# A change to a kernel

A Trainium2 kernel in raw Bass. Each change is traced through the code before it is run; then its result is given, and at the end why.

## The inputs

From the reference program:

~~~python
D_MODEL = 1024
BATCH = 1
SEQ = 256
DEPTH = 2
DEC_BATCH = 8
DEC_SEQ = 1
PAST_LEN = 1024
PAGE_SIZE = 128
N_META = 16
N_EVEN = (DEPTH + 1) // 2
N_ODD = DEPTH // 2
CHUNK = 128
RET_HEADS = 4
RET_DK = 64
RET_DV = 128
S5_WIDTH = 512
S5_GROUP = 16
S5_GROUPS = S5_WIDTH // S5_GROUP
S5_STATE = 64
RWKV_HEAD = 64
RWKV_WIDTH = 512
RWKV_HEADS = RWKV_WIDTH // RWKV_HEAD
LORA_W = 64
LORA_A = 64
LORA_G = 128
RWKV_PROJ = 3 * RWKV_WIDTH + LORA_W + LORA_A + LORA_G
RWKV_GN_EPS = 64e-5
MLA_HEADS = 8
Q_LORA = 384
KV_LORA = 256
QK_NOPE = 64
QK_ROPE = 32
V_HEAD = 64
MLA_WIDTH = MLA_HEADS * V_HEAD
MLA_SCALE = (QK_NOPE + QK_ROPE) ** -0.5
ROPE_THETA = 10000.0
N_EGROUPS = 4
E_PER_GROUP = 4
N_EXPERTS = N_EGROUPS * E_PER_GROUP
FINE_TOPK = 2
D_EXPERT = 256
DN_ALPHA = (2 * DEPTH) ** 0.25
DN_BETA = (8 * DEPTH) ** -0.25
EVEN_IN = 2 * RET_HEADS * RET_DK + 2 * RET_HEADS * RET_DV + S5_WIDTH
EVEN_OUT = RET_HEADS * RET_DV + S5_WIDTH
ODD_OUT = RWKV_WIDTH + MLA_WIDTH
~~~

The reference program's inputs, by name, type and shape:

~~~text
x_prompt: float32 [1, 256, 1024]
x_sample: float32 [8, 1, 1024]
state_ret: float32 [1, 8, 4, 64, 128]
state_s5_re: float32 [1, 8, 32, 64]
state_s5_im: float32 [1, 8, 32, 64]
state_wkv: float32 [1, 8, 8, 64, 64]
state_shift: float32 [1, 8, 1792]
cache_kv: float32 [80, 1, 128, 256]
cache_krope: float32 [80, 1, 128, 32]
page_table: int32 [8, 8]
meta_tokens: float32 [16, 1024]
ev_w_in: float32 [1, 1024, 2048]
ret_gn_g: float32 [1, 512]
ret_gn_b: float32 [1, 512]
s5_a_re: float32 [1, 32, 64]
s5_a_im: float32 [1, 32, 64]
s5_log_dt: float32 [1, 32]
s5_b_re: float32 [1, 32, 64, 16]
s5_b_im: float32 [1, 32, 64, 16]
s5_c_re: float32 [1, 32, 16, 64]
s5_c_im: float32 [1, 32, 16, 64]
s5_d: float32 [1, 512]
s5_w_glu: float32 [1, 512, 512]
s5_b_glu: float32 [1, 512]
ev_w_out: float32 [1, 1024, 1024]
od_w_in: float32 [1, 1024, 2464]
rwkv_mu: float32 [1, 1792]
rwkv_w0: float32 [1, 512]
rwkv_w2: float32 [1, 64, 512]
rwkv_a0: float32 [1, 512]
rwkv_a2: float32 [1, 64, 512]
rwkv_g2: float32 [1, 128, 512]
rwkv_k_k: float32 [1, 512]
rwkv_k_a: float32 [1, 512]
rwkv_r_k: float32 [1, 8, 64]
rwkv_gn_g: float32 [1, 512]
rwkv_gn_b: float32 [1, 512]
mla_q_norm: float32 [1, 384]
mla_w_qb: float32 [1, 384, 768]
mla_kv_norm: float32 [1, 256]
mla_w_uk: float32 [1, 256, 8, 64]
mla_w_uv: float32 [1, 256, 8, 64]
od_w_out: float32 [1, 1024, 1024]
ln1_g: float32 [2, 1024]
ln1_b: float32 [2, 1024]
ln2_g: float32 [2, 1024]
ln2_b: float32 [2, 1024]
moe_w_coarse: float32 [2, 1024, 4]
moe_b_coarse: float32 [2, 4]
moe_w_fine: float32 [2, 4, 1024, 4]
moe_b_fine: float32 [2, 4, 4]
moe_w_gate: float32 [2, 16, 1024, 256]
moe_w_up: float32 [2, 16, 1024, 256]
moe_w_down: float32 [2, 16, 256, 1024]
~~~

## The kernel

This version passes the check below. Parts that the changes do not touch are left out, as marked.

~~~python
import itertools
import math
from contextlib import ExitStack
import numpy as np
import concourse.bass as bass
from concourse import mybir
F32 = mybir.dt.float32
I32 = mybir.dt.int32
ALU = mybir.AluOpType
ACT = mybir.ActivationFunctionType
AX = mybir.AxisListType
P = 128
D = 1024
KD = D // P
NM, SEQ, NB = 16, 256, 8
NPR = NM + SEQ
NT = NPR + NB
# ... lines 18 to 23 left out
ALPHA = 4.0 ** 0.25
RH, RDK, RDV = 4, 64, 128
SG_N, SC_N, SP_N = 32, 16, 64
GP = SG_N // 2
# ... lines 28 to 40 left out
NE, DE = 16, 256
NG, EG = 4, 4
CAP = 64
NQ = NE // 2
BIG = 1.0e30
CONSTS = [("ident", P), ("ones", P), ("blk", P), ("id64", 64), ("perm64", P), ("perm32", P),
          ("cosd", NT), ("sind", NT), ("cosr", NT), ("sinr", NT),
# ... lines 48 to 54 stand in the diff
    COFF[_n] = (_o, _w)
    _o += _w
NCONST = _o
def const_table():
    c = {n: np.zeros((P, w), np.float64) for n, w in CONSTS}
    i = np.arange(P)
    c["ident"] = np.eye(P)
    c["ones"][:] = 1.0
    c["id64"] = (i[:, None] % 64 == np.arange(64)[None, :]).astype(float)
# ... lines 64 to 70 left out
    pos = np.concatenate([np.arange(NPR), np.full(NB, PAST)]).astype(np.float32)
    for d, names in ((64, ("cosd", "sind")), (32, ("cosr", "sinr"))):
        inv = (10000.0 ** (-np.arange(0, d, 2, dtype=np.float32) / np.float32(d))).astype(np.float32)
        ang = (pos[None, :] * inv[:, None]).astype(np.float32)[i % (d // 2)]
        c[names[0]], c[names[1]] = np.cos(ang.astype(np.float64)), np.sin(ang.astype(np.float64))
    logg = np.log1p(-np.exp2(-5.0 - np.arange(RH)))
    x = np.arange(NPR)
    diff = x[None, :] - i[:, None]
    c["retmask"] = np.concatenate([np.where(diff >= 0, np.exp(logg[h] * np.maximum(diff, 0)), 0.0) for h in range(RH)], 1)
    c["kdec"] = np.stack([np.exp(logg[h] * np.maximum(NPR - 1 - (128 * t + i), 0)) for t in range(3) for h in range(RH)], 1)
    h_of = (i // 4) % RH
    c["gam"] = np.exp(logg[h_of])[:, None]
    c["selbh"] = ((i[:, None] // 4 // RH == np.arange(RH * NB)[None, :] % NB) &
                  (h_of[:, None] == np.arange(RH * NB)[None, :] // NB)).astype(float)
# ... lines 85 to 87 left out
    ca, cb = a % WC, np.arange(WC)[None, :]
# ... lines 89 to 94 left out
    c["scan"] = np.broadcast_to((x % WC != 0).astype(float), (P, NPR))
    c["causal"] = np.where(b <= a, 0.0, -BIG)
    c["curmask"] = np.where(i[:, None] // 32 + 4 * (np.arange(2 * NB)[None, :] // NB) == np.arange(2 * NB)[None, :] % NB, 0.0, -BIG)
    c["rank"] = np.broadcast_to(np.array([4.0, 3.0, 2.0, 1.0]), (P, 4))
    c["eps"] = np.broadcast_to(np.array([1e-5, 64e-5, 1e-6, 0.0]), (P, 4))
    c["before"] = (a < b).astype(float)
# ... lines 101 to 106 stand in the diff
        ("rwkv_a0", 4), ("rwkv_k_k", 4), ("rwkv_k_a", 4), ("rwkv_r_k", 4), ("rwkv_gn_g", 4), ("rwkv_gn_b", 4),
        ("mla_q_norm", 3), ("mla_kv_norm", 2), ("ln1_g", 16), ("ln1_b", 16), ("ln2_g", 16), ("ln2_b", 16)]
VOFF = {}
_o = 0
for _n, _w in VECS:
    VOFF[_n] = _o
    _o += _w
NVEC = _o
NSLOT = 6
SLOTF = 2048
EV_ORDER = [6, 7, 0, 1, 2, 3, 4, 5]
S_EV, S_GLU, S_EVO = 0, 8, 9
S_MOE = [13, 78]
NEXTRA = 3
S_OD = 61
S_QB, S_UKV, S_ODO = 71, 73, 74
# ... lines 123 to 128 left out
    def claim(self):
        if not (isinstance(self.n, int) and self.n < self.deep):
            self.eng.wait_ge(self.free, self.n - (self.deep - 1))
        return self._next()
    def take(self):
        self.eng.wait_ge(self.full, self.n + 1)
        return self._next()
# ... lines 136 to 142 left out
    def mark(self, ins, sem):
        ins.then_inc(sem, 1)
        self.n[sem.name] = self.n.get(sem.name, 0) + 1
    def do(self, ins, sem=None):
        sem = self.own if sem is None else sem
        self.mark(ins, sem)
        self.eng.wait_ge(sem, self.n[sem.name])
# ... lines 150 to 165 left out
HOME = slot_homes()
BEFORE = {n: max((m for m in range(n) if HOME[m] == HOME[n]), default=None) for n in HOME}
def program(nc, a, outs):
    sems = {}
    with ExitStack() as ctx:
        def sb(name, shape, dt=F32):
            return ctx.enter_context(nc.sbuf_tensor(name, shape, dt))
        def sem(name):
            return ctx.enter_context(nc.semaphore(name))
        def ev(name):
            if name not in sems:
                sems[name] = sem(name)
            return sems[name]
# ... lines 179 to 183 left out
        XT = sb("x_fm", [P, KD, NT])
        RES = sb("residual", [P, KD, NT])
        SLOT = sb("weight_slots", [P, NSLOT, SLOTF])
        S = sb("scratch", [P, SCRATCH])
# ... lines 188 to 193 left out
        v_full, v_free, a_full, a_free = sem("v_full"), sem("v_free"), sem("a_full"), sem("a_free")
        w_in = [sem(f"w_in{i}") for i in range(NSLOT + NEXTRA)]
        dve_step, act_step, pool_step = sem("dve_step"), sem("act_step"), sem("pool_step")
# ... lines 197 to 200 left out
        def cst(name):
            o, w = COFF[name]
            return CST[:, o:o + w]
# ... lines 204 to 206 left out
        def part(o, *dims):
            n = int(np.prod(dims))
            assert o + n <= SCRATCH, (o, dims)
            v = S[:, o:o + n]
            if len(dims) == 1:
                return v
            names = "abcd"[:len(dims)]
            return v.rearrange("p (" + " ".join(names) + ") -> p " + " ".join(names), **dict(zip(names[1:], dims[1:])))
        def slot_view(n, k, c, o=0):
            i = HOME[n]
            v = SLOT[:, i, o:o + k * c] if i < NSLOT else part(EXTRA + SLOTF * (i - NSLOT), SLOTF)[:, o:o + k * c]
            return v.rearrange("p (k c) -> p k c", k=k)
        def resv(o, *dims):
            v = RES[:, :, :].rearrange("p k t -> p (k t)")[:, o:o + int(np.prod(dims))]
# ... lines 221 to 224 left out
        ident = cst("ident")
        eps = {1e-5: cst("eps")[:, 0:1], 64e-5: cst("eps")[:, 1:2], 1e-6: cst("eps")[:, 2:3]}
        QK, GATE, VF, UF = (part(o, 4, NT) for o in (M_QK, M_GATE, M_VF, M_UF))
        XTOK, VROW = part(M_R4, 3, D), part(M_R4 + 3072, P)
        UTOK = part(M_R4, 3, 512)
        BI = part(M_R1, 2, GP, CL, SC_N)
        UC = part(M_R4, CL, 512)
        TP = part(M_R2, 2, GP, CL, SC_N)
        BIT = part(M_R2, 2, GP, P)
        TD = part(M_R3, 2, GP, CL + 1, SC_N)
# ... lines 235 to 237 left out
        CP = part(M_R5, 2, GP, CL + 1, SC_N)
        UG = resv(0, SG_N, UCOL)
        UCQ = part(M_INJ, 2, 8, CL, SC_N)
        INJ = part(M_INJ, 2, GP, UCOL)
        HS = part(M_HS, 2, GP, HCOL)
        BRAW, CN = part(M_HS, 2, GP, SC_N), part(M_HS + 512, 2, 2, P)
        PW = part(M_PW, 2, CL + 1, GP)
        SV = part(M_SV, 4, GP)
        BB, CTT = part(M_BB, 2, GP, SC_N), part(M_BB + 512, 2, GP, SC_N)
        ROWS = resv(0, 15, P)
        A_RE, A_IM, LDT = ROWS[0:GP, 0, :], ROWS[0:GP, 1, :], ROWS[0:GP, 2, 0:2]
# ... lines 249 to 252 left out
        SROW = part(M_R4 + 3072, D)
# ... lines 254 to 258 left out
        HF = part(M_BB, 2, NB, GP)
        HFP = part(M_BB + 256, 2, GP)
        QT = -(-NCH // 4)
        PX = resv(SG_N * UCOL, 2, QT, GP)
        TX = part(M_R1, 2, 2, GP, QT)
# ... lines 264 to 270 left out
        XG = part(5312, 2, KD, P)
        DSP = part(7360, 3, NE, CAP)
        DSPT = part(10432, NQ, NT)
        YG = part(12672, NQ, D)
        DSPW = part(20864, 3, NE, CAP)
        XW, XSIL, XHB = part(12672, 3, SLOTF), part(18816, 2, NT), part(19376, 2, NT)
        XCT, XC, XROW = part(19936, NT), part(20216, 3, NE), part(20264, NT)
# ... lines 278 to 285 stand in the diff
            (XTOK[:, 1, :], a["x_prompt"][0, P - NM:2 * P - NM, :]),
            (XTOK[0:NM, 2, :], a["x_prompt"][0, 2 * P - NM:SEQ, :]),
            (XTOK[NM:NM + NB, 2, :], a["x_sample"].rearrange("b s d -> (b s) d")),
            (ident, a["consts"][:, 0:P]),
        ]
        const_load = (CST[:, P:NCONST], a["consts"][:, P:NCONST])
        def rows_of(name):
            v = a[name]
            if len(v.shape) == 3:
# ... lines 295 to 297 left out
        s5_loads = [
            (A_RE, a["s5_a_re"][0].rearrange("(g two) s -> g (two s)", two=2)),
            (A_IM, a["s5_a_im"][0].rearrange("(g two) s -> g (two s)", two=2)),
            (LDT, a["s5_log_dt"].rearrange("l (g two) -> (l g) two", two=2)),
# ... lines 302 to 317 left out
        for j, s in enumerate(EV_ORDER):
            fills[S_EV + j] = [(slot_view(S_EV + j, KD, 256), a["ev_w_in"][0].rearrange("(k p) c -> p k c", p=P)[:, :, 256 * s:256 * s + 256])]
        w9 = slot_view(S_OD + OD_ORDER.index(9), KD, 256)
# ... lines 321 to 324 left out
        fills[S_GLU] = [(slot_view(S_GLU, 4, 512), a["s5_w_glu"][0].rearrange("(k p) c -> p k c", p=P))]
        for j in range(4):
            fills[S_EVO + j] = [(slot_view(S_EVO + j, KD, 256), a["ev_w_out"][0].rearrange("(k p) c -> p k c", p=P)[:, :, 256 * j:256 * j + 256])]
        for l in range(2):
            for e in range(NE):
                n = S_MOE[l] + 6 * (e // 2) + e % 2
                fills[n] = [(slot_view(n, KD, DE), a["moe_w_gate"][l, e].rearrange("(p k) c -> p k c", p=P))]
                fills[n + 2] = [(slot_view(n + 2, KD, DE), a["moe_w_up"][l, e].rearrange("(p k) c -> p k c", p=P))]
                fills[n + 4] = [(slot_view(n + 4, 2, D), a["moe_w_down"][l, e].rearrange("(k p) c -> p k c", p=P))]
        for i, j in enumerate(OD_ORDER):
            fills[S_OD + i] = od9 if j == 9 else [(slot_view(S_OD + i, KD, 256), odw[:, :, 256 * j:256 * j + 256])]
        for j in range(2):
            fills[S_QB + j] = [(slot_view(S_QB + j, 3, 384), a["mla_w_qb"][0].rearrange("(k p) c -> p k c", p=P)[:, :, 384 * j:384 * j + 384])]
        fills[S_UKV] = [(slot_view(S_UKV, 2, 512), a["mla_w_uk"][0].rearrange("(k p) h n -> p k (h n)", p=P)),
                        (slot_view(S_UKV, 2, 512, 1024), a["mla_w_uv"][0].rearrange("(k p) h n -> p k (h n)", p=P))]
        for j in range(4):
            fills[S_ODO + j] = [(slot_view(S_ODO + j, KD, 256), a["od_w_out"][0].rearrange("(k p) c -> p k c", p=P)[:, :, 256 * j:256 * j + 256])]
        def landed(n):
            return sum(16 * len(fills[m]) for m in range(n + 1) if HOME[m] == HOME[n])
# ... lines 344 to 346 left out
        slot_done = {}
        mark = {}
        def bc(v, shape, at):
            return v.unsqueeze(at).to_broadcast(shape)
# ... lines 351 to 870 left out
                ins = dve.tensor_tensor_scan(CS[:, m, 0:NPR], cst("scan"), SW[:, m, 0:NPR], 0.0, ALU.mult, ALU.add)
# ... lines 872 to 1067 left out
        def odd_act(act, A, s, empty, std, moe):
            def mixed(m):
                b = A.take()
                act.activation(PR[:, m, :], b[:, 0:NT], ACT.Copy)
                act.activation(XM[:, m, :], b[:, 0:NT], ACT.Identity, scale=OMU[:, m:m + 1]).then_inc(a_free, 1)
# ... lines 1073 to 1092 left out
            for m in range(4):
                act.activation(K2[:, m, :], AS[:, m, :], ACT.Identity, scale=vec("rwkv_k_a", m), bias=KAB[:, m:m + 1]).then_inc(ev("k2_scaled"), 1)
# ... lines 1095 to 1109 left out
            act.activation(ATF[:, :, 0:NPR], ATF[:, :, 0:NPR], ACT.Exp, scale=-DECAY).then_inc(ev("exps"), 1)
            act.activation(KLF[:, :, 0:NPR], KLF[:, :, 0:NPR], ACT.Exp, scale=DECAY).then_inc(ev("exps"), 1)
            act.activation(RTF[:, :, 0:NPR], CS[:, :, 0:NPR], ACT.Exp, scale=-DECAY).then_inc(ev("exps"), 1)
            act.activation(KTF[:, :, 0:NPR], CS[:, :, 0:NPR], ACT.Exp, scale=DECAY).then_inc(ev("exps"), 1)
            act.activation(PL[:, :, 0:8], CS[:, :, WC - 1:8 * WC:WC], ACT.Exp, scale=-DECAY)
            act.activation(PL[:, :, 8], CS[:, :, NPR - 1], ACT.Exp, scale=-DECAY).then_inc(ev("exps"), 1)
            act.activation(SMP[:, 1], SW[:, :, NPR:NT], ACT.Exp, scale=-DECAY).then_inc(ev("exps"), 1)
# ... lines 1117 to 1129 left out
            def queries(h):
# ... lines 1131 to 1133 left out
                act.activation(QS8[64:128, h // 2, :], b[64:128, NPR:NT], ACT.Identity, scale=SCALE).then_inc(w_free, 1)
# ... lines 1135 to 1138 left out
            def rotary_rows():
                for h in range(MH):
                    if h % 4 == 0:
                        act.wait_ge(ev("qr_sum"), h // 4 + 1)
                    act.activation(Q96[64:96, h, :], QRF[32 * (h % 4):32 * (h % 4) + 32, h // 4, :], ACT.Identity, scale=SCALE).then_inc(ev("q_rope"), 1)
# ... lines 1144 to 1148 left out
            def exps(h):
# ... lines 1150 to 1156 left out
                act.nop().then_inc(w_free, 2)
# ... lines 1158 to 1166 left out
            def beside(tt, k=None):
# ... lines 1168 to 1207 left out
                elif k == 9:
# ... lines 1209 to 1211 left out
                    act.activation(K96[64:96], bc(KRR[64:96], [32, MH, NT], 1), ACT.Copy).then_inc(ev("k96_rope"), 1)
# ... lines 1213 to 1245 left out
            def sample_exps(g):
                act.wait_ge(ev("ss_ready"), g + 1)
                for part_, at in ((SCS[g], 2), (SCUR[:, g, :], 3)):
                    act.activation(part_, part_, ACT.Exp, bias=STS[:, g, 0:1], accum_out=STS[:, g, at:at + 1]).then_inc(ev("ps_exp"), 1)
# ... lines 1250 to 1259 left out
        def odd_pool(pool, s):
            def sum_start(l):
                pool.wait_ge(ev("ln_done"), KD * (2 * l + 1))
                pool.tensor_scalar(RES[:, :, :], XT[:, :, :], ALPHA, None, ALU.mult).then_inc(ev("sum_start"), 1)
            def weights_of(l, g):
# ... lines 1265 to 1267 left out
                for t in range(3):
                    pool.tensor_tensor(DSPW[:, t, e, :], DSP[:, t, e, :], bc(COMB[:, t, e], [P, EG, CAP], 2), ALU.mult).then_inc(ev("dspw_ready"), 1)
# ... lines 1270 to 1289 left out
            pool.wait_ge(*slot_done[S_MOE[0] + 3 * NE - 1])
            for dst, src in od_loads:
                pool.dma_start(dst, src).then_inc(ev("od_in"), 16)
# ... lines 1293 to 1381 left out
        def _(pe):
            V, A = Ring(pe, VB, v_full, v_free), Ring(pe, AB, a_full, a_free)
            H, G = Ring(pe, HB2, h_full, h_free), Ring(pe, GB2, g_full, g_free)
            def close(ring, ins, name=None):
                ins.then_inc(ring.full, 1)
                if name:
                    mark[name] = (ring.free, ring.n)
            def until(name):
                pe.wait_ge(*mark[name])
            def slot(n):
                pe.wait_ge(w_in[HOME[n]], landed(n))
# ... lines 1393 to 1522 left out
            for j in range(2):
                ins = pe.transpose(b[0:GP, P * (2 + j):P * (3 + j)], HFP[:, j, :], ident)
            close(V, ins, "h_rows")
            until("rope3")
            for h in range(2):
                b = V.claim()
                for m in range(4):
                    src = QK if h == 0 else VF
                    ins = pe.transpose(b[:NB, P * m:P * m + P], src[:, m, NPR:NT], ident)
# ... lines 1532 to 1575 left out
            close(V, pe.matmul(b[:, 0:RH * NB], PARTO, cst("selbh"), start=True, stop=True), "o_smp")
            def fm_sums(src, kmat, tiles, together, name, ready, ring=V):
                if ready:
                    pe.wait_ge(ev(ready), fm_sums.n.setdefault(ready, 0) + 1)
                    fm_sums.n[ready] += 1
                for m in range(tiles):
                    if m == 0 or not together:
                        b = ring.claim()
                    ins = pe.matmul(b[:, 0:NT], kmat, src[:, m, :], start=(m == 0 or not together), stop=(m == tiles - 1 or not together))
# ... lines 1585 to 1601 stand in the diff
            fm_sums(OSQ, cst("ones"), 4, False, "hn_var", "hn_sq", A)
            def over_capacity_pe(l):
                pe.wait_ge(ev("over_known"), l + 1)
                over = pe.value_load(OVER[0:1, l:l + 1], min_val=0, max_val=1)
                with pe.If(over > 0):
                    until(f"moe_out{l}")
                    pe.wait_ge(ev(f"x_comb{l}"), 1)
# ... lines 1609 to 1612 left out
                    with pe.Fori(0, NE) as e:
                        pe.wait_ge(ev(f"x_w{l}"), e * 48 + 48)
                        pe.wait_ge(ev(f"x_row{l}"), e + 1)
                        for f in range(2):
                            for bank, j in ((4, 0), (0, 1)):
                                w = XW[:, j, :].rearrange("p (k c) -> p k c", k=KD)
                                for k in range(KD):
                                    pe.matmul(banks[bank + f][:, 0:NT], w[:, k, P * f:P * f + P], XT[:, k, :], start=(k == 0), stop=(k == KD - 1))
                        pe.matmul(banks[6][:, 0:NT], cst("ones")[0:NE, :], XROW[0:NE, :], start=True, stop=True).then_inc(ev(f"x_full{l}"), 1)
# ... lines 1622 to 1628 left out
            def out_and_moe(l, s_out):
                mixr, mixs = ((MIXR, MIXS), (MIXR1, MIXS1))[l]
                out0 = V.n
                halves = ((mixs, 4), (mixr, 0)) if l == 0 else ((mixr, 0), (mixs, 4))
                held = []
                def out_half(b, j, m2, which):
                    w = slot_view(s_out + j, KD, 256)
                    src, k0 = halves[which]
                    for k in range(4):
                        ins = pe.matmul(b[:, 0:NT], w[:, k0 + k, P * m2:P * m2 + P], src[:, k, :], start=(which == 0 and k == 0), stop=(which == 1 and k == 3))
                    return ins
                pe.wait_ge(ev("mix_ready"), 2 * l + 1)
                for j in range(2):
                    slot(s_out + j)
# ... lines 1643 to 1662 stand in the diff
                    pe.wait_ge(ev("ln_done"), KD * 2 * l + k + 1)
                    g, w0 = 32 * (k % 4), 20 * (KD * l + k)
                    ins = pe.matmul(b[g:g + 32, 0:NT], RWF[:, w0:w0 + 32], XT[:, k, :], start=(k < 4), stop=(k >= 4))
                close(V, ins, f"lg{l}")
                def x_turned(t):
                    c0, r = TT[t]
                    for h in range(2):
                        b = A.claim()
                        for i in range(4):
                            ins = pe.transpose(b[:r, P * i:P * i + P], XT[:, 4 * h + i, c0:c0 + r], ident)
# ... lines 1673 to 1676 left out
                for t, (c0, r) in enumerate(TT):
                    ins = pe.matmul(b[:r, 32 * t:32 * t + 20], LG4[:, c0:c0 + r], cst("sum4"), start=True, stop=True)
# ... lines 1679 to 1684 left out
                for t, (c0, r) in enumerate(TT):
                    for u in range(t):
                        pe.matmul(b[:, NE * t:NE * t + NE], cst("ones"), one(u), start=(u == 0), stop=False)
                    pe.matmul(b[:, NE * t:NE * t + NE], cst("before32" if t == 2 else "before")[:r, :], one(t), start=(t == 0), stop=True)
                for t, (c0, r) in enumerate(TT):
                    ins = pe.matmul(b[:, 3 * NE:4 * NE], cst("ones")[:r, :], one(t), start=(t == 0), stop=(t == 2))
# ... lines 1691 to 1695 left out
                def pack(q, half):
# ... lines 1697 to 1704 left out
                    for c, b in enumerate(xg[q]):
                        for t in range(2):
                            ins = pe.matmul(b[:, f], XTM[:, t, 4 * half + c, :], slots(t, slice(0, P)), start=False, stop=(t == 1))
                        if half == 1:
                            ins.then_inc(v_full, 1)
                    mark[f"xg{l}"] = (v_free, V.n)
                def rows_of_slots(q0, q1):
                    pe.wait_ge(ev("dispatch_ready"), NG * l + (q1 - 1) // 2 + 1)
                    b = V.claim()
                    for q in range(q0, q1):
                        for t, (c0, r) in enumerate(TT):
                            ins = pe.matmul(b[:, q:q + 1], DSP[:r, t, 2 * q:2 * q + 2, :].rearrange("p e c -> p (e c)"), cst("tokens")[:r, t:t + 1],
# ... lines 1717 to 1725 left out
                def gate_or_up(q, ring, n, name):
                    w = [slot_view(n + j, KD, DE) for j in range(2)]
                    b = ring.claim()
                    for k in range(KD):
                        for j in range(2):
                            if k == 0:
                                slot(n + j)
                            ins = pe.matmul(b[CAP * j:CAP * j + CAP, 0:DE], XG[:, q % 2, k, CAP * j:CAP * j + CAP], w[j][:, k, :], start=(k == 0), stop=(k == KD - 1))
# ... lines 1734 to 1748 left out
                def down(q):
                    n = s0 + 6 * q + 4
                    w = [slot_view(n + j, 2, D) for j in range(2)]
                    until(f"ht{l}")
                    for h in range(2):
                        b = G.claim()
                        for f in range(2):
                            for j in range(2):
                                if h == f == 0:
                                    slot(n + j)
                                ins = pe.matmul(b[CAP * j:CAP * j + CAP, :], HT[:, q % 2, f, CAP * j:CAP * j + CAP], w[j][:, f, 512 * h:512 * h + 512], start=(f == 0), stop=(f == 1))
# ... lines 1760 to 1762 left out
                def together(q0, q1, m0=0, m1=KD, name=None):
                    if q1 < NQ:
                        pe.wait_ge(*mark[f"dspt{l}_{q1 - 1}"])
                    for m in range(m0, m1):
# ... lines 1767 to 1798 left out
                ln_sums(2 * l + 1, moe0)
            out_and_moe(0, S_EVO)
            odd_pe(pe, V, A, close, until, slot, used, to_fm, project, fm_sums, out_and_moe)
        @block.vector
        def _(dve):
            V, H = Ring(dve, VB, v_full, v_free), Ring(dve, HB2, h_full, h_free)
            s = Steps(dve, dve_step)
            def until(name):
                dve.wait_ge(*mark[name])
            def empty(dst, width=None, rows=P):
                b = V.take()
                src = b[:rows, 0:width or int(np.prod(dst.shape[1:]))]
                s.do(dve.tensor_copy(dst, src if len(dst.shape) == 2 else src.rearrange("p (a b) -> p a b", a=dst.shape[1])), v_free)
            def mul(o, x, y):
                return dve.tensor_tensor(o, x, y, ALU.mult)
            def add(o, x, y):
                return dve.tensor_tensor(o, x, y, ALU.add)
            def sub(o, x, y):
                return dve.tensor_tensor(o, x, y, ALU.subtract)
            for k in range(KD):
                empty(XT[:, k, :])
# ... lines 1820 to 1826 stand in the diff
            s.do(mul(v2(t1), v2(aim), dt))
            MAGIC = 12582912.0
            s.do(dve.tensor_scalar(t2, t1, 1.0 / (2 * math.pi), None, ALU.mult))
            s.do(dve.tensor_scalar(t2, t2, MAGIC, None, ALU.add))
            s.do(dve.tensor_scalar(t2, t2, -MAGIC, None, ALU.add))
            c1, c2 = 6.28125, 0.0019350051879882812
            for c in (c1, c2, 2 * math.pi - c1 - c2):
                s.do(dve.scalar_tensor_tensor(t1, t2, -c, t1, ALU.mult, ALU.add))
            PI = 3.1415925
            s.do(dve.tensor_scalar(t2, t1, math.pi / 2, None, ALU.add))
            s.do(dve.tensor_scalar(t3, t2, PI, -2 * math.pi, ALU.is_gt, ALU.mult))
# ... lines 1838 to 1844 stand in the diff
            s.do(mul(t1, aim, aim))
            s.do(add(t0, t0, t1))
            s.do(dve.reciprocal(t4, t0))
            s.do(dve.tensor_scalar(t3, abr, -1.0, None, ALU.add))
            s.do(mul(t0, t3, are))
            s.do(mul(t1, abi, aim))
            s.do(add(t0, t0, t1))
# ... lines 1852 to 1854 left out
            s.do(sub(t0, t0, t1))
            s.do(mul(fi, t0, t4), ev("s5_rows"))
            b = V.take()
            s.do(dve.tensor_copy(SV.rearrange("p j g -> p (j g)"), b[:, 0:4 * GP]), v_free)
            b = V.take()
            s.do(dve.tensor_copy(CTT.rearrange("p j g c -> p (j g c)"), b[:, 0:512]), v_free)
            empty(VC[:, 0:NVEC])
            for t, (c0, r) in enumerate(TT):
                empty(UTOK[:r, t, :], 512, r)
# ... lines 1864 to 1867 left out
            def cmul(ore, oim, xr, xi, yr, yi, last=None, q1=q1, q2=q2):
                n, sh = int(np.prod(xr.shape[1:])), xr.shape
# ... lines 1870 to 1877 left out
                s.do(sub(ore, w1, w2))
# ... lines 1879 to 1881 left out
            for lo, n in ((1, 1), (1, 2), (1, 4)):
                step = [bc(PW[:, j, n, :], [P, n, GP], 1) for j in range(2)]
                cmul(PW[:, 0, n + 1:2 * n + 1, :], PW[:, 1, n + 1:2 * n + 1, :], PW[:, 0, 1:n + 1, :], PW[:, 1, 1:n + 1, :], *step)
            dve.wait_ge(ev("s5_in"), 16 * (len(s5_loads) - 7))
            fb = [bc(SV[:, 2 + j, :], [P, GP, SC_N], 2) for j in range(2)]
            cmul(BB[:, 0], BB[:, 1], BRAW[:, 0], BRAW[:, 1], *fb)
            shb = [P, GP, CL, SC_N]
# ... lines 1889 to 1891 left out
            for o, op in enumerate((ALU.subtract, ALU.add)):
                s.mark(mul(TP[:, 0], bb[0], powers(o)), dve_step)
                s.do(mul(TP[:, 1], bb[1], powers(1 - o)))
                s.do(dve.tensor_tensor(BI[:, o], TP[:, 0], TP[:, 1], op), ev("bi_ready") if o == 1 else None)
            sh = [P, GP, CL + 1, SC_N]
            cc = [bc(CTT[:, j], sh, 2) for j in range(2)]
            pw = [bc(PW[:, j].rearrange("p l g -> p g l"), sh, 3) for j in range(2)]
# ... lines 1899 to 1901 left out
            s.do(sub(CP[:, 0], w1, w2))
            s.do(mul(w1, cc[0], pw[1]))
            s.do(mul(w2, cc[1], pw[0]))
            s.do(dve.scalar_tensor_tensor(CP[:, 1], w1, -1.0, w2, ALU.mult, ALU.subtract), ev("cp_ready"))
# ... lines 1906 to 1908 left out
            while n < QT:
                m = min(n, QT - n)
                step = [bc(PX[:, j, n - 1, :], [P, m, GP], 1) for j in range(2)]
# ... lines 1912 to 1914 left out
            s.do(dve.tensor_copy(HS[:, :, :, NCH:HCOL], b[:, 0:256].rearrange("p (j b g) -> p j g b", j=2, g=GP)), v_free)
# ... lines 1916 to 1918 left out
            for c in range(QT):
# ... lines 1920 to 1928 left out
                if QT * (nq - 1) + c + 1 == NCH:
                    go = nq - 1
                    dve.wait_ge(*mark["kl"])
                    s.mark(sub(HFP[:, 0], w1[:, 0, :, go], w2[:, 1, :, go]), dve_step)
                    s.mark(add(HFP[:, 1], w1[:, 1, :, go], w2[:, 0, :, go]), dve_step)
                nxt = HS[:, :, :, c + 1:c + QT * (go - 1) + 2:QT]
                s.mark(sub(nxt[:, 0], w1[:, 0, :, 0:go], w2[:, 1, :, 0:go]), dve_step)
                s.do(add(nxt[:, 1], w1[:, 1, :, 0:go], w2[:, 0, :, 0:go]))
            w1, w2 = (q[:, 0:2 * GP].rearrange("p (j g) -> p j g", j=2) for q in (q1, q2))
            for q in range(1, 4):
# ... lines 1939 to 1943 left out
                for dst, px, t1, t2 in fixes:
                    for j, t in enumerate((t1, t2)):
                        m = mid[j].unsqueeze(1) if len(px.shape) == 3 else mid[j].unsqueeze(1).unsqueeze(3)
                        s.mark(mul(t, px, m.to_broadcast(list(px.shape))), dve_step)
                    dve.wait_ge(dve_step, s.n[dve_step.name])
                    s.do(add(dst, dst, t1))
                    s.mark(sub(dst[:, 0], dst[:, 0], t2[:, 1]), dve_step)
                    s.do(add(dst[:, 1], dst[:, 1], t2[:, 0]))
            h0 = [HS[:, j, :, NCH:HCOL].rearrange("p g b -> p b g") for j in range(2)]
            ab = [bc(SV[:, j, :], [P, NB, GP], 1) for j in range(2)]
# ... lines 1954 to 1956 left out
            for m in range(4):
                scale = RDK ** -0.5 if m < 2 else 1.0
                b = V.take()
                s.do(dve.scalar_tensor_tensor(rt2, b[:, 0:NT], scale, cst("sind"), ALU.mult, ALU.mult))
                s.do(dve.scalar_tensor_tensor(rt1, QK[:, m, :], scale, cst("cosd"), ALU.mult, ALU.mult))
# ... lines 1962 to 1964 left out
            s.do(dve.tensor_copy(HROW[0:GP, 2:4, :], b[0:GP, 256:512].rearrange("p (j f) -> p j f", j=2)), v_free)
            for h in range(2):
                empty(SROW[:NB, 512 * h:512 * h + 512], 512, NB)
            for t, (c0, r) in enumerate(TT):
                empty(KTOK[:r, t, :], 256, r)
            kd = cst("kdec").rearrange("p (t h) -> p t h", t=3)
            for t, (c0, r) in enumerate(PT):
                ins = mul(KDT[:r, t, :].rearrange("p (h d) -> p h d", h=RH), KTOK[:r, t, :].rearrange("p (h d) -> p h d", h=RH),
                          bc(kd[:r, t, :], [r, RH, RDK], 2))
                s.do(ins, ev("kdec_ready") if t == 2 else None)
            for m in range(4):
                b = V.take()
                chunks = b[:, 0:CL * HCOL].rearrange("p (t x) -> p x t", x=HCOL)
                s.mark(dve.scalar_tensor_tensor(YF[:, m, 0:NPR].rearrange("p (x t) -> p x t", t=CL), UF[:, m, 0:NPR].rearrange("p (x t) -> p x t", t=CL),
                                                vec("s5_d", m), chunks[:, 0:NCH, :], ALU.mult, ALU.add), dve_step)
                s.do(dve.scalar_tensor_tensor(YF[:, m, NPR:NT], UF[:, m, NPR:NT], vec("s5_d", m), b[:, NCH:HCOL], ALU.mult, ALU.add), v_free)
            for t, (c0, r) in enumerate(TT):
                empty(VTOK[:r, t, :], 512, r)
            msk = cst("retmask").rearrange("p (h x) -> p h x", h=RH)
# ... lines 1984 to 1990 left out
            s.do(dve.tensor_reduce(PARTO, TOUT.rearrange("p d v -> p v d"), AX.X, ALU.add), ev("parto_ready"))
# ... lines 1992 to 1995 left out
            def centre(x, sq, n):
                for m in range(4):
                    b = V.take()
                    s.do(dve.scalar_tensor_tensor(x[:, m, :], b[:, 0:NT], -1.0 / n, x[:, m, :], ALU.mult, ALU.add), v_free)
                s.do(mul(sq, x, x), ev("hn_sq"))
            def scale(x, sd, g, bias, out, last):
                until(last)
                s.do(dve.reciprocal(sd, sd))
                s.do(mul(x, x, sd))
                for m in range(4):
                    s.do(dve.tensor_scalar(out[:, m, :], x[:, m, :], vec(g, m), vec(bias, m), ALU.mult, ALU.add))
            until("o_fm")
            centre(OT, OSQ, RDV)
# ... lines 2009 to 2028 stand in the diff
                b = V.take()
                s.do(dve.tensor_copy(LG4, b[:, 0:NT]), v_free)
                b = V.take()
                for t, (c0, r) in enumerate(TT):
                    s.do(add(LG[:r, t, :], b[:r, 32 * t:32 * t + 20], RB[:r, l, :]), v_free if t == 2 else None)
                R = [RT[:, i, :, 0:4] for i in range(10)]
                r1 = [RT[:, i, :, 8:9] for i in range(10)]
                rank = bc(cst("rank"), [P, 3, 4], 1)
                b4 = lambda v: v.to_broadcast([P, 3, 4])
                def first_max(x, onehot, mx, tmp, tmp1, sem=None):
                    s.do(dve.tensor_reduce(mx, x, AX.X, ALU.max))
                    s.do(dve.tensor_tensor(tmp, x, b4(mx), ALU.is_equal))
                    s.do(mul(tmp, tmp, rank))
                    s.do(dve.tensor_reduce(tmp1, tmp, AX.X, ALU.max))
# ... lines 2043 to 2047 left out
                s.do(sub(R[2], lc, b4(r1[0])), ev("lc_shift"))
                s.do(mul(g4(w16), g4(LG[:, :, 4:20]), bc(R[0], [P, 3, 4, 4], 3)))
                s.do(dve.tensor_reduce(R[3], w16.rearrange("p t (g e) -> p t e g", g=4), AX.X, ALU.add))
                first_max(R[3], R[4], r1[3], R[1], r1[1])
                s.do(dve.scalar_tensor_tensor(R[5], R[4], -BIG, R[3], ALU.mult, ALU.add))
                first_max(R[5], R[6], r1[4], R[1], r1[1])
                s.do(add(R[7], R[4], R[6]))
                s.mark(mul(g4(PICK)[:, 0:2], bc(R[0][:, 0:2], [P, 2, 4, 4], 3), bc(R[7][:, 0:2], [P, 2, 4, 4], 2)), dve_step)
                r = TT[2][1]
                s.do(mul(g4(PICK)[:r, 2], bc(R[0][:r, 2], [r, 4, 4], 2), bc(R[7][:r, 2], [r, 4, 4], 1)), ev("pick_ready"))
                dve.wait_ge(dve_step, s.n[dve_step.name])
                s.do(sub(r1[5], r1[4], r1[3]), ev("lf_diff"))
                dve.wait_ge(ev("pick_spread"), 3 * l + 3)
                b = V.take()
                s.do(dve.scalar_tensor_tensor(PLACE, b[:, 0:3 * NE].rearrange("p (t e) -> p t e", t=3), 1.0, PICK, ALU.add, ALU.mult))
                s.do(dve.tensor_copy(CNT, b[:, 3 * NE:4 * NE]), v_free)
                def dispatch(g):
                    e = slice(EG * g, EG * g + EG)
                    for t in range(3):
                        ins = dve.tensor_tensor(DSP[:, t, e, :], bc(cst("iota"), [P, EG, CAP], 1), bc(PLACE[:, t, e], [P, EG, CAP], 2), ALU.is_equal)
# ... lines 2068 to 2071 left out
                def packed(q):
                    if q == 0:
                        for c in range(4):
                            empty(XG[:, q % 2].rearrange("p (half c) f -> p c half f", c=4)[:, c], 2 * P)
                    else:
                        for half in range(2):
                            empty(XG[:, q % 2, 4 * half:4 * half + 4, :].rearrange("p c f -> p (c f)"), 512)
                dispatch(0)
                s.do(dve.tensor_reduce(CNT[:, 0:1], CNT, AX.X, ALU.max))
                s.do(dve.tensor_scalar(OVER[:, l:l + 1], CNT[:, 0:1], CAP + 0.5, None, ALU.is_gt), ev("over_known"))
                dispatch(1)
                dve.wait_ge(ev("lc_exp"), 2 * l + 1)
                s.do(dve.tensor_reduce(r1[2], R[2], AX.X, ALU.add))
                s.do(dve.reciprocal(r1[2], r1[2]))
                dve.wait_ge(ev("lc_exp"), 2 * l + 2)
                s.do(dve.tensor_scalar(r1[6], r1[5], 1.0, None, ALU.add))
                s.do(dve.reciprocal(r1[6], r1[6]))
# ... lines 2089 to 2098 left out
                s.do(mul(g4(COMB), bc(R[0], [P, 3, 4, 4], 3), bc(R[4], [P, 3, 4, 4], 2)), ev("comb_ready"))
                def summed(m0, m1):
                    for m in range(m0, m1):
                        b = V.take()
                        s.do(add(RES[:, m, :], RES[:, m, :], b[:, 0:NT]), v_free)
# ... lines 2104 to 2122 left out
                with dve.If(over > 0):
                    mine = ev(f"x_dve{l}")
                    dve.tensor_scalar(PLACE, PLACE, CAP + 0.5, None, ALU.is_gt).then_inc(mine, 1)
# ... lines 2126 to 2130 left out
                    with dve.Fori(0, NE) as e:
# ... lines 2132 to 2140 left out
                        for m in range(KD):
                            ins = add(RES[:, m, :], RES[:, m, :], banks[m][:, 0:NT])
                        ins.then_inc(mine, 1)
                        dve.wait_ge(mine, e * 2 + 3)
                layer_norm(2 * l + 1)
            dve.wait_ge(ev("stores"), 16 * 6)
            out_and_moe(0)
            odd_dve(dve, V, s, until, empty, mul, add, sub, centre, scale, out_and_moe)
        @block.scalar
        def _(act):
            A, G = Ring(act, AB, a_full, a_free), Ring(act, GB2, g_full, g_free)
            s = Steps(act, act_step)
            for i, (dst, src) in enumerate(s5_loads[:-4]):
                act.dma_start(dst, src).then_inc(ev("s5_ab" if i < 3 else "s5_in"), 16)
            def empty(dst, width, f=ACT.Copy, rows=P, ring=A, **kw):
# ... lines 2156 to 2162 stand in the diff
            act.activation(ROWS[0:GP, 7, :], ROWS[0:GP, 4, :], ACT.Sin).then_inc(ev("sin_ready"), 1)
            act.activation(ROWS[0:GP, 8, :], ROWS[0:GP, 5, :], ACT.Sin).then_inc(ev("sin_ready"), 1)
            for m in range(4):
                empty(UF[:, m, :], NT)
            for m in range(4):
                empty(QK[:, m, :], NT)
            for m in range(2):
                empty(VF[:, m, :], NT)
            act.wait_ge(ev("bi_ready"), 1)
            for j in range(2):
                for g in range(0, GP, 4):
# ... lines 2174 to 2180 left out
            for m in range(2, 4):
                empty(VF[:, m, :], NT)
# ... lines 2183 to 2195 left out
            for m in range(4):
                empty(GATE[:, m, :], NT, ACT.Silu)
            act.wait_ge(ev("consts_in"), 16)
            act.wait_ge(ev("smp_in"), 16)
            s.mark(act.activation(RETS, RETS, ACT.Identity, scale=cst("gam")), act_step)
# ... lines 2201 to 2209 left out
            for m in range(4):
                empty(YF[:, m, :], NT, ACT.Sigmoid, bias=vec("s5_b_glu", m))
            for h in range(RH):
                empty(OT[:, h, 0:NPR], NPR)
            def std(sd, n, e, ring_tiles):
                for m in range(ring_tiles):
# ... lines 2216 to 2233 stand in the diff
                for t, (c0, r) in enumerate(TT):
                    for h in range(2):
                        b = A.take()
                        if t < 2:
                            act.activation(XTM[:r, t, :, 64 * h:64 * h + 64], b[:r, 0:512].rearrange("r (p k) -> r k p", k=KD), ACT.Copy).then_inc(a_free, 1)
                        else:
# ... lines 2240 to 2244 left out
                act.activation(RT[:, 2, :, 0:4], RT[:, 2, :, 0:4], ACT.Exp).then_inc(ev("lc_exp"), 1)
# ... lines 2246 to 2249 left out
                act.activation(RT[:, 5, :, 8:9], RT[:, 5, :, 8:9], ACT.Exp).then_inc(ev("lc_exp"), 1)
                for q in range(NQ):
                    empty(SIL[:, q % 2, :], DE, ACT.Silu, ring=G)
                    if q > 0:
                        empty(DSPT[:, q - 1, :], NT, ring=G)
                    if q == NQ - 1:
                        empty(DSPT[:, q, :], NT, ring=G)
                    for h in range(2):
                        empty(YG[:, q, 512 * h:512 * h + 512], 512, ring=G)
# ... lines 2259 to 2265 left out
                layer_norm(2 * l + 1, "ln2_g", "ln2_b", l)
            moe(0)
            odd_act(act, A, s, empty, std, moe)
        @block.gpsimd
        def _(pool):
# ... lines 2271 to 2273 left out
            for dst, src in vec_loads:
                pool.dma_start(dst, src).then_inc(ev("vec_in"), 16)
            for dst, src in s5_loads[-4:]:
                pool.dma_start(dst, src).then_inc(ev("h0_in"), 16)
            s.do(pool.memset(RWF[:, 2 * KD * 20:], 0.0))
            pool.wait_ge(w_in[HOME[S_EV + 1]], landed(S_EV + 1))
# ... lines 2280 to 2284 left out
            for dst, src in router_loads:
                pool.dma_start(dst, src).then_inc(ev("router_in"), 16)
# ... lines 2287 to 2297 left out
            s.do(pool.tensor_tensor(TOUT, bc(KS, [P, 16, RDV], 2), bc(VS, [P, 16, RDV], 1), ALU.mult))
            s.do(pool.tensor_tensor(RETS, RETS, TOUT, ALU.add), ev("rets_ready"))
            s.do(pool.tensor_tensor(TOUT, RETS, bc(QS, [P, 16, RDV], 2), ALU.mult), ev("read_out"))
            odd_pool(pool, s)
        @block.sync
        def _(sp):
            out_n = {}
            def store(dst, src, sem="stores"):
                sp.dma_start(dst, src).then_inc(ev(sem), 16)
                out_n[sem] = out_n.get(sem, 0) + 16
            def fill(n):
                if HOME[n] < NSLOT:
                    if BEFORE[n] is not None:
                        sp.wait_ge(*slot_done[BEFORE[n]])
                else:
# ... lines 2313 to 2316 left out
                    else:
                        sp.wait_ge(*slot_done[BEFORE[n]])
                for dst, src in fills[n]:
                    sp.dma_start(dst, src).then_inc(w_in[HOME[n]], 16)
# ... lines 2321 to 2337 left out
            for dst, src in x_loads:
                sp.dma_start(dst, src).then_inc(ev("x_in"), 16)
# ... lines 2340 to 2403 left out
~~~

## The check

Each version is built for the chip and then run in the instruction-level simulator with its race detector on. The run must end, and the outputs must be finite and agree with the reference within bounds. A version can fail by a data race, a semaphore race, a deadlock, NaN or inf, wrong values, a read of memory that it has not written, or a refusal by the build. The simulator fills memory that was never written with NaN and refuses most reads of bytes that still belong to an earlier tile.

## Change 1, to the kernel above

~~~diff
--- before.py
+++ after.py
@@ -48,7 +48,7 @@
           ("retmask", RH * NPR), ("kdec", 3 * RH), ("gam", 1), ("selbh", NB * RH),
           ("inclT", P), ("strictT", WC), ("m2T", WC), ("m2N", WC), ("id32", WC),
           ("off2", WC), ("off4", WC), ("off8", WC), ("off16", WC),
-          ("scan", NPR), ("causal", P), ("curmask", 2 * NB), ("rank", 4), ("eps", 4), ("before", P), ("before32", P), ("iota", CAP), ("tokens", 3), ("sum4", 20)]
+          ("scan", NPR), ("causal", P), ("curmask", 2 * NB), ("rank", 4), ("eps", 4), ("before", P), ("before32", P), ("iota", CAP), ("tokens", 3), ("sum4", 20), ("quarter", 4)]
 COFF = {}
 _o = 0
 for _n, _w in CONSTS:
@@ -101,6 +101,7 @@
     c["before32"] = (a < b % 32).astype(float)
     c["iota"] = np.broadcast_to(np.arange(1, CAP + 1)[None, :].astype(float), (P, CAP))
     c["sum4"] = (i[:, None] % 32 == np.arange(20)[None, :]).astype(float)
+    c["quarter"] = (i[:, None] // 32 == np.arange(4)[None, :]) / 32.0
     c["tokens"] = i[:, None] + 128.0 * np.arange(3)[None, :]
     return np.ascontiguousarray(np.concatenate([c[n] for n, _ in CONSTS], 1).astype(np.float32))
 VECS = [("ret_gn_g", 4), ("ret_gn_b", 4), ("s5_d", 4), ("s5_b_glu", 4), ("rwkv_mu", 14), ("rwkv_w0", 4),
@@ -278,8 +279,10 @@
         ROWOF = ctx.enter_context(nc.sbuf_tensor("row_of_slot", [P, NQ], I32))
         x_dram = dram("x_rows_dram", [NT, D])
         OVER = ctx.enter_context(nc.sbuf_tensor("over_capacity", [P, 2], I32))
-        LSQ, LSD = part(8200, KD, NT), part(10440, NT)
+        LSQ, LSD, LSF = part(8200, KD, NT), part(11000, NT // 4), part(10440, NT)
         LG4 = part(10720, NT)
+        QC = NT // 4
+        WS4, WS1, WSB, MEAN = part(5504, 4, KD), part(5536, KD), part(4480, KD, P), part(5560, NT)
         x_loads = [
             (XTOK[0:NM, 0, :], a["meta_tokens"]),
             (XTOK[NM:P, 0, :], a["x_prompt"][0, 0:P - NM, :]),
@@ -1585,17 +1588,25 @@
                     if m == tiles - 1 or not together:
                         close(ring, ins, name)
             fm_sums.n = {}
+            def square_sums(c, b, m0, m1):
+                for m in range(m0, m1):
+                    pe.wait_ge(ev("ln_sq"), KD * c + m + 1)
+                    for g in range(4):
+                        ins = pe.matmul(b[32 * g:32 * g + 32, 0:QC], cst("ones")[:, 0:32], LSQ[:, m, QC * g:QC * g + QC], start=(m == 0), stop=(m == KD - 1))
+                if m1 == KD:
+                    close(A, ins, "ln_var")
+            def spread_scale(c):
+                pe.wait_ge(ev("ln_scaled"), (KD + 1) * c + 1)
+                b = V.claim()
+                close(V, pe.matmul(b[:, 0:NT], cst("ones"), LSF, start=True, stop=True), "ln_scale")
             def ln_sums(c, free0):
                 b = V.claim()
                 for m in range(KD):
                     pe.wait_ge(v_free, free0 + m + 1)
                     ins = pe.matmul(b[:, 0:NT], cst("ones"), RES[:, m, :], start=(m == 0), stop=(m == KD - 1))
                 close(V, ins, f"ln_mean{c}")
-                b = A.claim()
-                for m in range(KD):
-                    pe.wait_ge(ev("ln_sq"), KD * c + m + 1)
-                    ins = pe.matmul(b[:, 0:NT], cst("ones"), LSQ[:, m, :], start=(m == 0), stop=(m == KD - 1))
-                close(A, ins, "ln_var")
+                square_sums(c, A.claim(), 0, KD)
+                spread_scale(c)
             until("o_fm")
             until("o_smp")
             fm_sums(OT, cst("ones"), 4, False, "hn_mean", None)
@@ -1643,20 +1654,31 @@
                     for m2 in range(2):
                         held.append(V.claim())
                         out_half(held[-1], j, m2, 0)
+                mean = A.claim()
+                for k in range(KD):
+                    pe.matmul(mean[:, 0:NT], cst("ones"), XT[:, k, :], start=(k == 0), stop=False)
                 pe.wait_ge(ev("mix_ready"), 2 * l + 2)
                 for j in range(4):
                     if j >= 2:
                         slot(s_out + j)
                     for m2 in range(2):
+                        if j == 3 and m2 == 1:
+                            pe.wait_ge(ev("col_sums"), l + 1)
+                            for src, k0 in halves:
+                                for k in range(4):
+                                    ins = pe.matmul(mean[:, 0:NT], WSB[:, k0 + k, :], src[:, k, :], start=False, stop=(k0 + k == (3 if l == 0 else 7)))
+                            close(A, ins, f"ln_mean{2 * l}")
                         if j < 2:
                             b = held[2 * j + m2]
                         else:
                             b = V.claim()
                             out_half(b, j, m2, 0)
                         out_half(b, j, m2, 1).then_inc(v_full, 1)
-                    slot_done[s_out + j] = (v_full, out0 + 2 * j + 2)
+                    slot_done[s_out + j] = (v_free, out0 + 2 * j + 2)
                 mark[f"out{l}"] = (v_free, V.n)
-                ln_sums(2 * l, out0)
+                squares = A.claim()
+                square_sums(2 * l, squares, 0, KD)
+                spread_scale(2 * l)
                 pe.wait_ge(ev("router_in"), 16 * len(router_loads))
                 b = V.claim()
                 for k in range(KD):
@@ -1820,7 +1842,7 @@
             dve.wait_ge(ev("s5_ab"), 16 * 3)
             row = [ROWS[0:GP, i, :] for i in range(15)]
             are, aim, _, t0, t1, t2, t3, sn, cs, mag, t4, abr, abi, fr, fi = row
-            dve.wait_ge(ev("dt_ready"), 1)
+            dve.wait_ge(ev("sin_ready"), 1)
             dt = bc(row[2][:, 4:6], [GP, 2, SP_N], 2)
             v2 = lambda r: r.rearrange("p (a b) -> p a b", a=2)
             s.do(mul(v2(t0), v2(are), dt), ev("mag_arg"))
@@ -1838,7 +1860,7 @@
             s.do(add(t2, t2, t3))
             s.do(dve.tensor_scalar(t2, t2, PI, -PI, ALU.min, ALU.max))
             s.do(dve.tensor_scalar(t1, t1, PI, -PI, ALU.min, ALU.max), ev("sin_arg"))
-            dve.wait_ge(ev("sin_ready"), 3)
+            dve.wait_ge(ev("sin_ready"), 4)
             s.do(mul(abr, mag, cs))
             s.do(mul(abi, mag, sn))
             s.do(mul(t0, are, are))
@@ -2009,20 +2031,46 @@
             scale(OT, OSD, "ret_gn_g", "ret_gn_b", OT, "hn_var")
             until("proj7")
             s.do(mul(MIXR, OT, GATE), ev("mix_ready"))
+            def scaled(c):
+                dve.wait_ge(ev("lsd_ready"), c + 1)
+                s.do(dve.reciprocal(LSD, LSD))
+                shape = [P, 4, QC]
+                s.mark(mul(LSF.rearrange("p (g t) -> p g t", g=4), bc(LSD, shape, 1), bc(cst("quarter"), shape, 2)), ev("ln_scaled"))
+                b = V.take()
+                for m in range(KD):
+                    s.mark(mul(RES[:, m, :], RES[:, m, :], b[:, 0:NT]), ev("ln_scaled"))
+                dve.wait_ge(ev("ln_scaled"), (KD + 1) * (c + 1))
+                dve.nop().then_inc(v_free, 1)
             def layer_norm(c):
                 b = V.take()
                 for m in range(KD):
                     ins = dve.scalar_tensor_tensor(RES[:, m, :], b[:, 0:NT], -1.0 / D, RES[:, m, :], ALU.mult, ALU.add)
                     s.mark(ins, ev("ln_centred") if m < KD - 1 else v_free)
-                dve.wait_ge(ev("lsd_ready"), c + 1)
-                s.do(dve.reciprocal(LSD, LSD))
-                for m in range(KD):
-                    s.mark(mul(RES[:, m, :], RES[:, m, :], LSD), ev("ln_scaled"))
+                scaled(c)
             def out_and_moe(l):
-                for m in range(KD):
+                s_out = (S_EVO, S_ODO)[l]
+                def column_sums(j):
+                    dve.wait_ge(w_in[HOME[s_out + j]], landed(s_out + j))
+                    s.mark(dve.tensor_reduce(WS4[:, j, :], slot_view(s_out + j, KD, 256), AX.X, ALU.add), dve_step)
+                column_sums(0)
+                column_sums(1)
+                for m in range(KD - 1):
+                    if m == 2:
+                        column_sums(2)
+                    if m == 4:
+                        column_sums(3)
+                        dve.wait_ge(dve_step, s.n[dve_step.name])
+                        s.do(dve.tensor_reduce(WS1, WS4.rearrange("p j k -> p k j"), AX.X, ALU.add))
+                        s.do(dve.tensor_scalar(WSB, bc(WS1, [P, KD, P], 2), 1.0 / ALPHA, None, ALU.mult), ev("col_sums"))
                     b = V.take()
                     s.do(dve.scalar_tensor_tensor(RES[:, m, :], XT[:, m, :], ALPHA, b[:, 0:NT], ALU.mult, ALU.add), v_free)
-                layer_norm(2 * l)
+                until(f"ln_mean{2 * l}")
+                for m in range(KD - 1):
+                    s.mark(sub(RES[:, m, :], RES[:, m, :], MEAN), ev("ln_centred"))
+                s.do(dve.scalar_tensor_tensor(RES[:, KD - 1, :], XT[:, KD - 1, :], ALPHA, MEAN, ALU.mult, ALU.subtract))
+                b = V.take()
+                s.do(add(RES[:, KD - 1, :], RES[:, KD - 1, :], b[:, 0:NT]), v_free)
+                scaled(2 * l)
                 s.mark(dve.memset(PICK, 0.0), dve_step)
                 s.do(dve.memset(LG, 0.0))
                 dve.wait_ge(ev("router_in"), 16 * len(router_loads))
@@ -2156,7 +2204,7 @@
                 b = ring.take()
                 return act.activation(dst, b[:rows, 0:width], f, **kw).then_inc(ring.free, 1)
             act.wait_ge(ev("s5_ab"), 16 * 3)
-            act.activation(ROWS[0:GP, 2, 4:6], LDT, ACT.Exp).then_inc(ev("dt_ready"), 1)
+            act.activation(ROWS[0:GP, 2, 4:6], LDT, ACT.Exp).then_inc(ev("sin_ready"), 1)
             act.wait_ge(ev("mag_arg"), 1)
             act.activation(ROWS[0:GP, 9, :], ROWS[0:GP, 3, :], ACT.Exp).then_inc(ev("sin_ready"), 1)
             act.wait_ge(ev("sin_arg"), 1)
@@ -2216,18 +2264,20 @@
                     empty(sd[:, m, :], NT, ACT.Sqrt, scale=1.0 / n, bias=eps[e])
             std(OSD, RDV, 1e-5, 4)
             def layer_norm(c, g, bias, l):
+                if c % 2 == 0:
+                    empty(MEAN, NT, ACT.Identity, scale=ALPHA / D)
                 for m in range(KD):
                     if m < KD - 1:
                         act.wait_ge(ev("ln_centred"), (KD - 1) * c + m + 1)
                     else:
-                        act.wait_ge(*mark[f"ln_mean{c}"])
+                        act.wait_ge(*mark[f"out{l}" if c % 2 == 0 else f"ln_mean{c}"])
                     act.activation(LSQ[:, m, :], RES[:, m, :], ACT.Square).then_inc(ev("ln_sq"), 1)
                 b = A.take()
-                act.activation(LSD, b[:, 0:NT], ACT.Sqrt, scale=1.0 / D, bias=eps[1e-5]).then_inc(ev("lsd_ready"), 1)
+                act.activation(LSD, b[:, 0:QC], ACT.Sqrt, scale=1.0 / D, bias=eps[1e-5]).then_inc(ev("lsd_ready"), 1)
                 act.wait_ge(ev("lsd_ready"), c + 1)
                 act.nop().then_inc(a_free, 1)
                 for m in range(KD):
-                    act.wait_ge(ev("ln_scaled"), KD * c + m + 1)
+                    act.wait_ge(ev("ln_scaled"), (KD + 1) * c + m + 2)
                     act.activation(XT[:, m, :], RES[:, m, :], ACT.Identity, scale=vec(g, KD * l + m), bias=vec(bias, KD * l + m)).then_inc(ev("ln_done"), 1)
             def moe(l):
                 layer_norm(2 * l, "ln1_g", "ln1_b", l)
~~~

### Trace

1. The diff in order.
- A `quarter` constant (4 columns) is added.
- `LSD` becomes 70 columns at 11000, `LSF` takes 10440, and `WS4`, `WS1`, `WSB` and `MEAN` are placed in 4480..5839.
- PE: variance sums split over four quadrants (`square_sums`), and a new `spread_scale` uses one V bank. The mean of even norms accumulates in an A bank from `XT` and `WSB`. `slot_done` of the output weights moves from `v_full` to `v_free`.
- DVE: `dt_ready` folds into `sin_ready` (1, then 4). New `scaled(c)` has 9 `ln_scaled` counts per norm and a nop on `v_free`. New `column_sums`; even norms subtract `MEAN`.
- ACT: fills `MEAN`, reads `QC` columns, and its waits are renumbered.

2. `sin_ready`. ACT raises it at dt (1), mag (2) and the two sines (3, 4). The mag Exp waits for `mag_arg`, which DVE raises only after its wait for 1. Only ACT raises it, so 1 means dt and 4 means all of them. This closes.

3. Quadrant sums. NT = 280 and QC = 70. For g = 0 the output is b[0:32, 0:70] from tokens 0..69; for g = 3 it is b[96:128, 0:70] from tokens 210..279. Does one `start` clear another group's bits? The Trainium skill's PSUM page makes the zero region bank × written quadrant, and each group owns one quadrant. At m=0 each starts, at m=7 each stops. `LSD = sqrt` reads all 128 rows, all of them written.

4. Spreading back. `LSF[p,g,t] = LSD[p,t] * (p//32==g)/32`. A ones matmul sums 32 equal rows, giving the reciprocal deviation of token 70g+t in every row. The multiply reads one PSUM operand and one SBUF operand, which is legal.

5. Algebra of the mean. `WS4[:, j, k]` sums 256 columns and `WS1` sums over j. `WSB` is divided by ALPHA, and the activation scales by ALPHA/D. The result is (ALPHA·ΣX + Σout)/D. `stop` falls at k0+k = 3 for l=0 (mixr last) and 7 for l=1 (mixs last), as the order of `halves` requires.

6. Can PE and DVE block each other? PE issues relative banks 0..6, then waits for `col_sums`. DVE raises that at m=4, after freeing banks 0..3. With a V depth of 4, claim 6 needs three frees, so it proceeds. The exact length of `VB` is left out, but four banks are held at once. DVE then takes 4, 5 and 6 and waits for `ln_mean`, met when ACT empties the mean bank. Only afterwards does it take bank 7, which PE issues after closing the mean. No cycle. A order is mean, squares on PE; MEAN, LSD on ACT.

7. Slot reuse. Slot s_out is released at `v_free` ≥ out0+2, raised by DVE's m=1 instruction. `column_sums(0)` and `column_sums(1)` stand before it on the in-order DVE, and sum 2 precedes m=2, whose slot needs out0+6. Sum 3 precedes out0+8. Each sum waits for `landed`. This closes.

8. ACT's waits. `ln_centred` rises 7 per norm in both forms. For m=7 on an even norm, `out{l}` is out0+8, raised by the final `add`. `ln_scaled` is 9c+1 for LSF and 9c+m+2 for RES m; ACT waits for exactly 9c+m+2, PE for 9c+1. These agree.

9. Scratch. LSF ends at 10719, LG4 at 10999 and LSD at 11069, so they are disjoint. WSB ends at 5503, WS4 at 5535, WS1 at 5543, and MEAN spans 5560..5839. XG starts at 5312 but is written after routing. DSPT (10432..12671) is consumed by PE before the odd norm's sums. Where MIXR, MIXS and their odd forms lie is left out.

10. The nop. `scaled` ends with `dve.wait_ge(ev("ln_scaled"), (KD + 1) * (c + 1))` and `dve.nop().then_inc(v_free, 1)`. As a release to PE it is sound, because all nine instructions have completed. But who else counts `v_free`? `Steps.mark` does `self.n[sem.name] = self.n.get(sem.name, 0) + 1`, and `do` waits with `self.eng.wait_ge(sem, self.n[sem.name])`. The nop bypasses `mark`, so the hardware count gains one that `s.n` does not. The removed code had no such increment: the DVE `v_free` increments printed here passed through `s`.

11. Numbers. Let both counts be N before the nop of c=0. After it, the semaphore reads N+1 and `s.n` reads N. The next `s.do(dve.tensor_copy(LG4, b[:, 0:NT]), v_free)` sets `s.n` to N+1 and waits for N+1, already met while the copy runs. PE reads LG4 under waits that are left out. The next V bank's adds at t=0 and t=1 wait on `dve_step` and are safe. The t=2 `add(LG[:r, t, :], ...)` uses `v_free`: `s.n` becomes N+2, and the LG4 copy has already brought the semaphore to N+2. So the wait passes before this add completes. The group maxima of LG follow, their exact call being in omitted lines; the printed later read `g4(LG[:, :, 4:20])` has waited steps between.

12. A fully printed instance: `centre`, handed to `odd_dve`. After c=0 and c=1 the lag is 2. Its four `s.do(dve.scalar_tensor_tensor(x[:, m, :], ...), v_free)` are followed by `s.do(mul(sq, x, x), ev("hn_sq"))`, which reads x[:, 3]. For m=3 the wait asks for a value reached two frees earlier. No wait stands between the write of x[:, 3] and its read. Does the FIFO queue close this? The Trainium skill's VectorE page says it does not: the per-op DRAIN does not make a same-engine read-after-write safe, and a following op was measured reading the writer's last columns stale.

13. Could `V.take` restore the order? It waits on `v_full`, raised by PE for a bank; no take stands between the last `x` write and `mul`. PE's own waits use true counts, so banks are recycled correctly. The harm is confined to DVE's self-waits, and it grows by one per norm.

14. Weighing. The arithmetic, the bank order and the renumbered waits hold. The unseen placement of the mix buffers is a smaller risk. The uncounted `v_free` increment disarms every later `s.do(..., v_free)`, on every schedule: first possible at the t=2 logits add, certain by line in `centre`. The forecast is a data race between a DVE write and the next DVE read of the same bytes.

Verdict before the run: it fails with a data race (chance of passing: 14 in 100).

### Result

The version failed with a data race.

~~~text
RaceCondition: Single-core race (core 0)
READ(scratch) without proper synchronization with prior op WRITE(scratch) which is DVE instruction #281, but this READ is only synchronized with DVE instructions through #280.
Prior Instruction I-6716 : DVE TensorTensor wait:S[dve_step]>=193 out=[dt.float32@scratch_set+1576:[[31130, 24], [1, 20]]] in=[dt.float32@bank0_set+64:[[512, 24], [1, 20]], dt.float32@router_b_set:[[40, 24], [1, 20]]] op=AluOpType.add  update:S[v_free]++1
Current Instruction I-6718 : DVE TensorReduce wait:S[v_free]>=60 out=[dt.float32@scratch_set+1608:[[31130, 128], [16, 3]]] in=[dt.float32@scratch_set+1536:[[31130, 128], [20, 3], [1, 4]]] op=AluOpType.max axis=AxisListType.X  update:S[dve_step]++1
~~~

## Trying a fix

Steps 10 and 11 found this. Writer I-6716 is the t=2 `add` into `LG`, raising `v_free`; reader I-6718 is the `TensorReduce` waiting for `v_free` >= 60, which is N+2 with N = 58. Passing the nop through `s.mark` makes that wait 61 and also cures `centre`.

~~~diff
--- before.py
+++ after.py
@@ -2041,5 +2041,5 @@
                     s.mark(mul(RES[:, m, :], RES[:, m, :], b[:, 0:NT]), ev("ln_scaled"))
                 dve.wait_ge(ev("ln_scaled"), (KD + 1) * (c + 1))
-                dve.nop().then_inc(v_free, 1)
+                s.mark(dve.nop(), v_free)
             def layer_norm(c):
                 b = V.take()
~~~

The semaphore still gains one from the nop, so PE's ring counts are unchanged, while `s.n` now gains the same one. Every later `s.do(..., v_free)` therefore waits for its own instruction, in both layers. No wait can exceed the increments issued, so no deadlock comes from it. The remaining risk is a fault hidden so far: the placement of `WSB`, `MEAN` and `LSD` against the odd layer's left-out buffers. Chance of passing: 80 in 100.

The patched version passed the check.

The run confirms that the counted nop closes the reported race and that no second fault shows in the simulator; the patched version was not run on a chip. The patch cures the fault: the later `s.do(..., v_free)` waits again cover their own instruction. It gives up no part of the change and adds no wait instruction. The printed `nop` on `a_free` needs no such mend: ACT raises `a_free` by plain `then_inc`, not through `s`, so no `s.n` count of it can fall behind.

## Why change 1 failed

The rule that decides the case is that a read on the same engine, with no explicit drain between, needs a wait that covers the write's completion. It stands in the message and on the Trainium skill's VectorE page. Before the change `layer_norm` had no such nop, so the count in `s.n` kept step with `v_free`.

A chip is exposed too: the VectorE page measures stale reads between consecutive DVE ops without a semaphore, though this pair was not run there.

The trace in hindsight. The forecast was right. Steps 10 and 11 decided it, and step 14 holds: the count ran ahead of every later `s.do(..., v_free)` wait. After the first norm such a wait loses only the latest raise; after two norms it loses the latest two. Step 14 called the t=2 add only possible, because its first reader is left out; the message shows that the race is there, and that the reader is a max reduce. The failing run stopped before step 12's `centre` case in the odd layer; the patched version restores its count as well. Step 9 left the place of the mix buffers open; the patched version's pass settles that for the simulator.

To carry over. When a change adds a semaphore increment outside a helper that counts increments for its own waits, check every later wait the helper makes on that semaphore; the hardware count runs ahead and the wait no longer covers the latest instruction.
